# A change to a kernel

A Trainium2 kernel in Tile. Each change is traced through the code before it is run; then its result is given, and at the end why.

## The inputs

From the reference program:

~~~python
D_MODEL = 1024
BATCH = 1
SEQ = 256
DEPTH = 2
GRID_W = 64
CTX_LEN = 256
CHUNK = 64
GLA_HEADS = 4
GLA_DK = 64
GLA_DV = 128
GLA_GATE_RANK = 16
GLA_GATE_TAU = 16.0
ATT_Q_HEADS = 8
ATT_KV_HEADS = 2
ATT_HEAD_DIM = 64
ATT_GROUP = ATT_Q_HEADS // ATT_KV_HEADS
ROPE_AXIS_DIM = ATT_HEAD_DIM // 2
ROPE_THETA = 10000.0
Q_BLOCK = 128
HGRN_HEADS = 8
HGRN_DF = 128
HGRN_DV = D_MODEL // HGRN_HEADS
D_FF = ((8 * D_MODEL + 3 * 256 - 1) // (3 * 256)) * 256
EVEN_SIZES = (GLA_HEADS * GLA_DK, GLA_HEADS * GLA_DK, GLA_HEADS * GLA_DV, GLA_HEADS * GLA_DV, 2 * GLA_GATE_RANK,
              ATT_Q_HEADS * ATT_HEAD_DIM, ATT_KV_HEADS * ATT_HEAD_DIM, ATT_KV_HEADS * ATT_HEAD_DIM)
ODD_SIZES = (HGRN_HEADS * HGRN_DF,) * 3 + (HGRN_HEADS * HGRN_DV,) * 2
EVEN_MIX = GLA_HEADS * GLA_DV + ATT_Q_HEADS * ATT_HEAD_DIM
ODD_MIX = HGRN_HEADS * HGRN_DV
N_EVEN = (DEPTH + 1) // 2
N_ODD = DEPTH // 2
EPS = 1e-6
ADA_CHUNKS = 6
H_A = 8
Q_LORA = 256
KV_LORA = 128
NOPE_DIM = 64
def setup_inputs(seed=0):
    out = dict(first_inputs(seed))
    for name, value in second_inputs(seed + 1).items():
        if name != "x":
            out[name + "_2"] = value
    return out
def setup_inputs(seed=0):
    import zlib
    import numpy as np
    out = dict(_drawn_inputs(seed))
    spreads = {}
    factors = {'norm_post_mix': 3.748,
     'norm_pre_ffn': 3.39,
     'norm_post_ffn': 4.23,
     'gla_b_gate': 8.0,
     'gla_out_norm': 5.585,
     'att_q_norm': 8.0,
     'att_k_norm': 8.0,
     'hgrn_lower_bounds': 8.0,
     'hgrn_out_norm': 6.597,
     'norm1_g_2': 8.0,
     'norm2_g_2': 6.705,
     'mla_q_norm_g_2': 8.0,
     'mla_w_uq_2': 4.082,
     'mla_kv_norm_g_2': 8.0,
     'mla_qn_g_2': 8.0,
     'mla_kn_g_2': 8.0,
     's5_a_re_f_2': 64.0,
     's5_a_im_f_2': 59.496,
     's5_b_re_f_2': 64.0,
     's5_b_im_f_2': 64.0,
     's5_c_re_f_2': 64.0,
     's5_c_im_f_2': 64.0,
     's5_log_dt_f_2': 64.0,
     's5_a_re_b_2': 64.0,
     's5_a_im_b_2': 59.832,
     's5_b_re_b_2': 64.0,
     's5_b_im_b_2': 64.0,
     's5_c_re_b_2': 64.0,
     's5_c_im_b_2': 64.0,
     's5_log_dt_b_2': 64.0}
    for name, (base, spread) in spreads.items():
        noise = np.random.default_rng([zlib.crc32(name.encode()), seed]).standard_normal(out[name].shape)
        drawn = base * np.exp(spread * noise) if base else spread * noise
        out[name] = jnp.asarray(drawn.astype(out[name].dtype))
    for name, factor in factors.items():
        out[name] = (out[name] * factor).astype(out[name].dtype)
    return out
~~~

## The kernel

This version passes the check below. Parts that the changes do not touch are left out, as marked.

~~~python
from contextlib import ExitStack
import numpy as np
import concourse.bass as bass
import concourse.tile as tile
from concourse import mybir
F32 = mybir.dt.float32
F32R = mybir.dt.float32r
I32 = mybir.dt.int32
AF = mybir.ActivationFunctionType
ALU = mybir.AluOpType
AX = mybir.AxisListType
PSUM = bass.MemoryType.PSUM
P = 128
# ... lines 14 to 21 left out
PACK = (("cc1", (8, 2)), ("cc2", (8, 2)), ("ident", (128,)), ("selmod", (8,)), ("sel4", (1,)),
        ("hsel", (2,)), ("perm32", (128,)), ("perm16", (32,)), ("blk64", (128,)), ("gains1", (2, 4, 8)),
# ... lines 24 to 29 left out
def in_turn(streams):
    streams = list(streams)
    while streams:
        for g in list(streams):
            if next(g, True) is None:
                yield
            else:
                streams.remove(g)
class Squares:
    def __init__(self, K, N, kt, rows, tag):
        self.K, self.N, self.kt, self.rows, self.tag, self.k, self.ps = K, N, kt, rows, tag, 0, None
    def add(self, src):
# ... lines 42 to 45 left out
        sq = K.sm.tile([P, 512], F32, tag="sq", name=K.n("sq"), bufs=2)
        K.nc.scalar.activation(sq[:rows, :N], src, AF.Square)
        j = k % 4
        K.nc.tensor.matmul(self.ps[32 * j:32 * j + 32, :N], K.ones[:rows, :32], sq[:rows, :N], start=k < 4,
                           stop=k + 4 >= self.kt, skip_group_check=True)
    def rstd(self):
        K, nc, N = self.K, self.K.nc, self.N
        used = 32 * min(self.kt, 4)
        cp = K.sm.tile([P, 512], F32, tag="nt", name=K.n("cp"), bufs=3)
        nc.vector.tensor_copy(cp[:used, :N], self.ps[:used, :N])
        nt = N // P
        p2 = K.psum(self.tag)
        for t in range(nt):
            nc.tensor.matmul(p2[:, t:t + 1], cp[:used, t * P:(t + 1) * P], K.sel4[:used], start=True, stop=True)
        r = K.sm.tile([P, 4], F32, tag="rs", name=K.n("rs"))
        K.rstd_rows(p2[:, :nt], self.kt * self.rows, nt, r[:, :nt])
        bc = K.psum(self.tag)
        for t in range(nt):
            nc.tensor.matmul(bc[:, t * P:(t + 1) * P], r[:, t:t + 1].to_broadcast([P, P]), K.ident,
                             start=True, stop=True)
        return bc
class Kern:
    def __init__(self, tc, A, ctx, dbg=None):
# ... lines 69 to 72 left out
        self.wp = ep(name="wp", bufs=3)
        self.mp = ep(name="mp", bufs=2)
        self.dr = ep(name="dr", bufs=1, space=bass.MemoryType.DRAM)
        self.Xp = ep(name="Xp", bufs=2)
        self.sm = ep(name="sm", bufs=4)
        self.ps = ep(name="ps", bufs=1, space=PSUM)
# ... lines 79 to 89 left out
    def n(self, s):
        self.uid += 1
        return f"{s}_{self.uid}"
    BANKS = {"pm": 1, "pl": 3, "pa": 2, "pb": 2}
    def psum(self, tag):
        return self.ps.tile([P, 512], F32, tag=tag, name=self.n(tag), bufs=self.BANKS[tag])
# ... lines 96 to 112 left out
    def split(self, raw, nk, C, eng=0):
        nc = self.nc
        hi = self.wp.tile([P, nk, C], F32R, tag="hi", name=self.n("hi"), bufs=3)
# ... lines 116 to 120 left out
        mm = self.nc.tensor.matmul
# ... lines 122 to 127 left out
    def linear_fm(self, *a, **k):
        for _ in self.linear_steps(*a, **k):
            pass
    def linear_steps(self, Wd, X, N, consume, xoff=0, kx=0, first=0, tick=False, ends=False):
        nt, _, nk, M = Wd.shape
        ks = [(k, kx + k) for k in range(nk)]
        def weights(c):
            raw = self.wp.tile([P, nk, M], F32, tag="raw", name=self.n("raw"), bufs=4)
# ... lines 136 to 140 left out
        for c in range(tail):
# ... lines 142 to 151 left out
            yield
        if tail < nt:
            ws = [weights(c) for c in range(tail, nt)]
            pss = [self.psum("pl") for _ in ws]
# ... lines 156 to 159 left out
    def linear_tm(self, Wd, X, ntt, consume):
        mm = self.nc.tensor.matmul
        nch, parts, _, nk, C = Wd.shape
        last = parts * nk - 1
        for c in range(nch):
            pss = [self.psum(t) for t in ("pl", "pl", "pl", "pa")[:ntt]]
            for h in range(parts):
                raw = self.wp.tile([P, nk, C], F32, tag="raw", name=self.n("raw"), bufs=4)
# ... lines 168 to 189 left out
    def mods_group(self, s, W, l, g, out, b, pool, bufs):
        nc = self.nc
        ps = self.psum("pm")
        for k in range(KT):
            for h in range(2):
                raw = pool.tile([P, 1024], F32, tag="mraw", name=self.n("mraw"), bufs=bufs)
# ... lines 196 to 200 left out
        cp = self.sm.tile([P, 512], F32, tag="sq", name=self.n("modcp"), bufs=2)
        nc.scalar.copy(cp, ps)
        p2 = self.psum("pm")
        for q in range(4):
            nc.tensor.matmul(p2[:, q * 8:(q + 1) * 8], cp[:, q * P:(q + 1) * P], self.selmod, start=True, stop=True)
        nc.vector.tensor_tensor(
            out[:, :, 2 * g:2 * g + 2, :].rearrange("p v c (jl q) -> p v (c jl) q", q=4),
            p2[:, :32].rearrange("p (q v j) -> p v j q", q=4, v=2),
            b[:, 16 * g:16 * g + 16].rearrange("p (j q) -> p j q", q=4)[:, None, :, :].to_broadcast([P, 2, 4, 4]),
            ALU.add)
    def rstd_rows(self, ss_tok, n, width, out):
        v = self.nc.vector
        ms = self.sm.tile([P, width], F32, tag=f"ms{width}", name=self.n("ms"), bufs=3)
        v.tensor_scalar(ms, ss_tok, 1.0 / n, EPS, ALU.mult, ALU.add)
        y = self.sm.tile([P, width], F32, tag=f"ms{width}", name=self.n("ms"), bufs=3)
        v.tensor_scalar(y.bitcast(I32), ms.bitcast(I32), -0.5, float(0x5F3759DF), ALU.mult, ALU.add)
        t = self.sm.tile([P, width], F32, tag=f"ms{width}", name=self.n("ms"), bufs=3)
        for i in range(3):
            v.tensor_tensor(t, y, y, ALU.mult)
            v.scalar_tensor_tensor(t, t, -0.5, ms, ALU.mult, ALU.mult)
            v.scalar_tensor_tensor(out if i == 2 else y, t, 1.5, y, ALU.add, ALU.mult)
    def rms_bc(self, src, N, kt=KT, rows=P, tag="pa"):
# ... lines 223 to 226 left out
    def squares(self, segs):
        return [Squares(self, b - a, KT, P, tag) for (v, a, b), tag in zip(segs, ("pa", "pb"))]
    def vecA(self, scale, gain, tag):
        t = self.sm.tile([P, 2, KT], F32, tag="vecA", name=self.n("vecA"))
        self.nc.vector.scalar_tensor_tensor(t, scale, 1.0, gain[:, None, :].to_broadcast([P, 2, KT]),
                                            ALU.add, ALU.mult)
        return t
    def vecP(self, m, gain):
        t = self.sm.tile([P, 2, KT], F32, tag="vecA", name=self.n("vecP"))
        self.nc.vector.tensor_tensor(t, m, gain[:, None, :].to_broadcast([P, 2, KT]), ALU.mult)
# ... lines 237 to 241 left out
    def norm_tiles(self, N):
        return [self.Xp.tile([P, KT, N], F32R, tag="X", name=self.n("X")) for _ in range(2)]
# ... lines 244 to 252 left out
    def norm_parts(self, X, x, Av, shift, segs, accs):
        nc = self.nc
        hi, lo = X
        for (v, a, b), bc in zip(segs, [acc.rstd() for acc in accs]):
            n = b - a
            for k in range(KT):
                t = self.sm.tile([P, 512], F32, tag="nt", name=self.n("nt"), bufs=3)[:, :n]
# ... lines 260 to 267 left out
    def residual_rms(self, x, y, Pv, segs, accs):
        nc = self.nc
        new = self.squares(segs)
        for (v, a, b), bc, acc2 in zip(segs, [acc.rstd() for acc in accs], new):
            n = b - a
            for k in range(KT):
                t = self.sm.tile([P, 512], F32, tag="nt", name=self.n("nt"), bufs=3)[:, :n]
# ... lines 275 to 278 left out
    def gated_readout_rows(self, ps_o, h, gain, pool, ss):
        nc = self.nc
        sq = self.sm.tile([P, 512], F32, tag="sq", name=self.n("sq"), bufs=2)
        n = ps_o.shape[1]
        nc.scalar.activation(sq[:, :n], ps_o, AF.Square)
        for tt in range(n // P):
            nc.tensor.matmul(ss[:, 2 * tt + h:2 * tt + h + 1], sq[:, tt * P:(tt + 1) * P], self.ones[:, :1],
# ... lines 286 to 292 left out
    def even_mixer(self, X, mix):
        nc, A = self.nc, self.A
        mm = nc.tensor.matmul
# ... lines 296 to 300 left out
        zp = self.psum("pa")
        for tt in range(4):
            mm(zp[:32, tt * P:(tt + 1) * P], V[:, tt, 640:672], self.ident, start=True, stop=True)
# ... lines 304 to 309 left out
        for t in range(2):
            a = mix.tile([P, 2, 512], F32, tag="g4", name=self.n("gla_a"), bufs=8)
            ab = mix.tile([P, 2, 512], F32, tag="g4", name=self.n("gla_ab"), bufs=8)
            for d in range(2):
                lp = self.psum("pa")
# ... lines 315 to 323 left out
        K2 = [mix.tile([P, 2, 512], F32, tag="g4", name=self.n("K2"), bufs=8) for _ in range(2)]
        Q2 = [mix.tile([P, 2, 512], F32, tag="g4", name=self.n("Q2"), bufs=8) for _ in range(2)]
        qd = [mix.tile([P, 512], F32, tag="qd", name=self.n("qd"), bufs=2) for _ in range(2)]
# ... lines 327 to 329 left out
        ss = self.psum("pb")
        gains = self.even_gains
        def consume(i, ps, *_):
# ... lines 333 to 340 left out
            elif i < 9:
                sq = self.sm.tile([P, 512], F32, tag="sq", name=self.n("sq"), bufs=2)
                nc.scalar.activation(sq, ps, AF.Square)
                j = 8 if i == 4 else 2 * (i - 5)
                for tt in range(4):
                    mm(ss[:, 10 * tt + j:10 * tt + j + 2], sq[:, tt * P:(tt + 1) * P], self.hsel, start=True, stop=True)
# ... lines 347 to 352 left out
        tiles = self.linear_steps(A["ew_fm"], X, 512, consume)
        for _ in range(4):
            next(tiles)
        M = []
        gla = in_turn([self.gla(t, ga[t], K2[t], Q2[t], qd[t], V, sog, gains, M, mix) for t in range(2)])
        for _ in tiles:
            next(gla)
        M += [self.Xp.tile([P, KT, 512], F32R, tag="X", name=self.n("M")) for _ in range(2)]
        for _ in in_turn([gla, self.gqa(qa, kg, ss, V, M, mix)]):
# ... lines 362 to 368 left out
    def gla(self, t, a, K2, Q2, qd, V, sog, gains, M, mix):
        nc = self.nc
        mm = nc.tensor.matmul
# ... lines 372 to 376 left out
        for h in range(2):
            ps = self.psum("pa")
# ... lines 379 to 383 left out
        for lev in range(7):
# ... lines 385 to 392 left out
            for h in range(2):
                ps = self.psum("pa")
# ... lines 395 to 397 left out
                nc.vector.copy_predicated(S[:, h].rearrange("p (t i) -> p t i", t=4),
                                          self.masks[:, lev, None, :].to_broadcast([P, 4, P]),
# ... lines 400 to 402 left out
            t2 = mix.tile([P, 2, nb], F32, tag=f"tot{t}_{lev}", name=self.n("tot"))
# ... lines 404 to 406 left out
            yield
        S128 = g4("S128")
        for h in range(2):
            ps = self.psum("pa")
# ... lines 411 to 420 left out
        for h in range(2):
            ps = self.psum("pa")
# ... lines 423 to 429 left out
        yield
        ss = self.psum("pa")
        oS = []
        for h in range(2):
            po = self.psum("pa")
            vs = slice((2 * t + h) * P, (2 * t + h + 1) * P)
            for j in range(2):
                mm(po[:, 256:512], V[:, j, vs], S256[:, h, j * 256:(j + 1) * 256], start=j == 0, stop=False,
                   skip_group_check=True)
            for tt in (2, 3, 0, 1):
                o = po[:, tt * P:(tt + 1) * P]
# ... lines 441 to 443 left out
            self.dbg(f"gla_o{2 * t + h}", po)
            oS.append(self.gated_readout_rows(po, h, gains[:, 2:3], mix, ss))
        r = self.sm.tile([P, 8], F32, tag="rs16", name=self.n("rs"))
        self.rstd_rows(ss[:, :8], P, 8, r)
        for h in range(2):
            bc = self.psum("pa")
            for tt in range(4):
                mm(bc[:, tt * P:(tt + 1) * P], r[:, tt * 2 + h:tt * 2 + h + 1].to_broadcast([P, P]), self.ident,
# ... lines 452 to 460 left out
    def gqa(self, qa, kg, ss, V, M, mix):
        nc, A = self.nc, self.A
        mm = nc.tensor.matmul
        r = self.sm.tile([P, 4, 10], F32, tag="rs40", name=self.n("rs"), bufs=2)
        self.rstd_rows(ss[:, :40], 64, 40, r.rearrange("p t h -> p (t h)"))
        rq = self.sm.tile([P, 4, 10], F32, tag="rs40", name=self.n("rq"), bufs=2)
        nc.vector.tensor_scalar(rq, r, 0.125, None, ALU.mult)
        bc = self.psum("pb")
        for h in range(2):
            for tt in range(4):
                mm(bc[64 * h:64 * h + 64, tt * P:(tt + 1) * P], r[:, tt, 8 + h:9 + h].to_broadcast([P, 64]),
                   self.ident, start=True, stop=True, skip_group_check=True)
        nc.vector.tensor_tensor(kg, kg, bc, ALU.mult)
        kz = [mix.tile([P, 512], F32, tag=f"kz{h}", name=self.n("kz")) for h in range(2)]
        cs = mix.tile([P, 2, 256], F32, tag="rope", name=self.n("rope"))
        nc.sync.dma_start(cs, A["rope0"])
        def rope(x, outs):
            sw = self.psum("pb")
            mm(sw[:, :256], self.perm32, x, start=True, stop=True)
            t = self.sm.tile([P, 512], F32, tag="nt", name=self.n("nt"), bufs=3)
            nc.vector.tensor_tensor(t[:, :256], sw[:, :256], cs[:, 1], ALU.mult)
            nc.vector.tensor_tensor(x, x, cs[:, 0], ALU.mult)
            for o, rs in outs:
                nc.vector.tensor_tensor(o[rs], x[rs], t[rs, :256], ALU.add)
        for h in range(2):
            rs = slice(64 * h, 64 * h + 64)
            nc.gpsimd.memset(kz[h][64 - 64 * h:128 - 64 * h, :], 0.0)
            nc.gpsimd.tensor_copy(kz[h][rs, :256], kg[rs, :256])
        rope(kg[:, 256:512], [(kz[h][:, 256:512], slice(64 * h, 64 * h + 64)) for h in range(2)])
        for t in range(4):
            rope(qa[:, t, 256:512], [(qa[:, t, 256:512], slice(0, P))])
        yield
        def units():
            for t in range(4):
                yield from self.pair_units(
                    [(qa[:, t], kz[h], V, slice(512 + 64 * h, 576 + 64 * h),
                      lambda tt, t=t, h=h: rq[:, tt, 2 * t + h:2 * t + h + 1]) for h in range(2)],
                    lambda po, t=t: self.put_hl(po, M, 4 + t))
        yield from self.attend(units(), mix)
    def odd_mixer(self, X, mix):
# ... lines 501 to 523 left out
        def proj(p):
            al, ac, Kl, Kc, Q2 = g4("al"), g4("ac"), g4("Kl"), g4("Kc"), g4("Q2")
            q = mix.tile([P, 2, 256], F32, tag="q", name=self.n("q"), bufs=2)
            def consume(i, ps, *_):
                if i < 4:
                    h, d = i // 2, 1 - i % 2
                    hd = 2 * p + h
                    for neg in range(2):
                        s = self.sm.tile([P, 512], F32, tag="nt", name=self.n("sg"), bufs=3)
# ... lines 533 to 550 left out
        for p in range(2):
            for _ in self.hgrn_pair(p, *st.pop(p), V, sog, gain, mix):
                pass
            st[p + 2] = proj(p + 2)
        for _ in in_turn([self.hgrn_pair(p, *st.pop(p), V, sog, gain, mix) for p in (2, 3)]):
            pass
        self.dbg("hgrn_o", sog)
        M = [self.Xp.tile([P, KT, 256], F32R, tag="X", name=self.n("M")) for _ in range(2)]
# ... lines 559 to 562 left out
    def hgrn_pair(self, p, al, ac, Kl, Kc, Q2, q, V, sog, gain, mix):
        nc = self.nc
        mm = nc.tensor.matmul
# ... lines 566 to 571 left out
        ps = self.psum("pa")
# ... lines 573 to 581 left out
        for lev in range(8):
# ... lines 583 to 585 left out
            if lev < 7:
                KC = g2("KC").rearrange("p h n -> p (h n)")
                nc.scalar.copy(vw(KC, 0, [[2 * m, nb], [m, 2], [1, m]]), vw(Kl, 0, pat))
                ps = self.psum("pa")
# ... lines 590 to 592 left out
                nc.vector.copy_predicated(S.rearrange("p h (t i) -> p (h t) i", t=2),
                                          self.masks[:, lev, None, :].to_broadcast([P, 4, P]),
                                          ps.rearrange("p (t i) -> p t i", t=4))
                nc.vector.tensor_tensor(vw(Kl, 0, pat), vw(Kl, 0, pat), self.dyadic(m, DS, nb, tl, "k"), ALU.mult)
            else:
                S128 = g2("S128")
                ps = self.psum("pa")
# ... lines 600 to 616 left out
            yield
        ss = self.psum("pb")
        oS = []
        for h in range(2):
            ps = self.psum("pb")
# ... lines 622 to 628 left out
            po = self.psum("pa")
            vs = slice((2 * p + h) * P, (2 * p + h + 1) * P)
            for j in range(2):
                mm(po[:, :256], V[:, j, vs], S256[:, j * 256:(j + 1) * 256], start=j == 0, stop=False,
                   skip_group_check=True)
            for tt in range(2):
                ts = slice(tt * P, (tt + 1) * P)
                mm(po[:, ts], V[:, 2 + tt, vs], S[:, h, ts], start=False, stop=False, skip_group_check=True)
                mm(po[:, ts], V[:, 3 - tt, vs], S128[:, h, ts], start=False, stop=True, skip_group_check=True)
            oS.append(self.gated_readout_rows(po[:, :256], h, gain, mix, ss))
        r = self.sm.tile([P, 8], F32, tag="rs16", name=self.n("rs"))
        self.rstd_rows(ss[:, :4], P, 4, r[:, :4])
        for h in range(2):
            bc = self.psum("pb")
            for tt in range(2):
                mm(bc[:, tt * P:(tt + 1) * P], r[:, tt * 2 + h:tt * 2 + h + 1].to_broadcast([P, P]), self.ident,
# ... lines 645 to 648 left out
    def attend(self, units, mix):
        last = None
        for u in units:
# ... lines 652 to 655 left out
            yield
        self.attend_v(*last, mix)
    def attend_s(self, u, mix):
# ... lines 659 to 662 left out
        for tt in (2 * seg, 2 * seg + 1):
            ps = self.psum("pl")
            nc.tensor.matmul(ps[:, :nk], q[:, tt * P:(tt + 1) * P], k[:, :nk], start=True, stop=True)
            mx = self.sm.tile([P, 2], F32, tag="mx", name=self.n("mx"))
            nc.vector.tensor_reduce(mx[:, 0:1], ps[:, :nk], AX.X, ALU.max, negate=True)
            nc.vector.tensor_tensor(mx[:, 1:2], mx[:, 0:1], scale(tt), ALU.mult)
            Pm = mix.tile([P, 512], F32, tag="Pm", name=self.n("Pm"), bufs=4)
            sm = self.sm.tile([P, 2], F32, tag="smx", name=self.n("smx"))
            nc.scalar.activation(Pm[:, :nk], ps[:, :nk], AF.Exp, bias=mx[:, 1:2], scale=scale(tt),
                                 accum_out=sm[:, 0:1])
            nc.vector.reciprocal(sm[:, 1:2], sm[:, 0:1])
            nc.vector.tensor_scalar(Pm[:, :nk], Pm[:, :nk], sm[:, 1:2], None, ALU.mult)
            Ps.append(Pm)
        return Ps
    def attend_v(self, u, Ps, mix):
        nc = self.nc
        V, vcols, seg, o, after = u[2], u[3], u[4], u[6](), u[7]
        nk = (seg + 1) * 256
        for i in range(nk // 256):
            pt = self.psum("pl")
            for kk in range(2):
                for qt in range(2):
                    kb = 2 * i + kk
                    nc.tensor.transpose(pt[:, kk * 256 + qt * P:kk * 256 + qt * P + P],
                                        Ps[qt][:, kb * P:(kb + 1) * P], self.ident)
            PT = mix.tile([P, 512], F32, tag="PT", name=self.n("PT"), bufs=2)
            if i == 0:
                nc.scalar.copy(PT, pt)
            else:
                nc.vector.tensor_copy(PT, pt)
            for kk in range(2):
                kb = 2 * i + kk
                nc.tensor.matmul(o, V[:, kb, vcols], PT[:, kk * 256:(kk + 1) * 256], start=kb == 0,
                                 stop=kb == nk // P - 1, skip_group_check=True)
        if after is not None:
            after()
    def pair_units(self, heads, put, tag="pb"):
        hold = []
        def out(h, seg):
            if not hold:
                hold.append(self.psum(tag))
            return hold[0][64 * h:64 * h + 64, 256 * seg:256 * seg + 256]
        for h, (q, k, V, cols, scale) in enumerate(heads):
            for seg in range(2):
                yield (q, k, V, cols, seg, scale, lambda h=h, seg=seg: out(h, seg),
                       (lambda: put(hold[0])) if h == 1 and seg == 1 else None)
    def put_hl(self, src, M, i):
        nc = self.nc
        n = src.shape[1]
        nc.scalar.copy(M[0][:, i, :n], src)
        nc.vector.tensor_tensor(M[1][:, i, :n], src, f32(M[0][:, i, :n]), ALU.subtract)
    def scaled_hl(self, tiles, gain, bc, mix, tag):
        nc = self.nc
        kt = len(tiles)
        hi = mix.tile([P, kt, 512], F32R, tag=tag + "h", name=self.n(tag + "h"))
        lo = mix.tile([P, kt, 512], F32R, tag=tag + "l", name=self.n(tag + "l"))
        for k, t in enumerate(tiles):
            nc.vector.scalar_tensor_tensor(t, t, gain[:, k:k + 1], bc, ALU.mult, ALU.mult)
            nc.scalar.copy(hi[:, k], t)
            nc.vector.tensor_tensor(lo[:, k], t, f32(hi[:, k]), ALU.subtract)
        return hi, lo
    def mla_ret_mixer(self, X, mix):
        nc, A = self.nc, self.A
        mm = nc.tensor.matmul
        V2 = mix.tile([P, 4, 544], F32, tag="V2", name="V2")
        def put(c, tt, ps):
            nc.scalar.copy(V2[:, tt, c * 272:(c + 1) * 272], ps)
        gn = self.mla_gains
        cqs = [mix.tile([P, 512], F32, tag="cq", name=self.n("cq"), bufs=3) for _ in range(3)]
        def g8(name, rows=P):
            return mix.tile([rows, 4, 512], F32, tag="g8", name=self.n(name), bufs=5)
        rq, rk, srg = g8("rq"), g8("rk"), g8("srg")
        def consume(i, ps, *_):
            if i < 3:
                nc.scalar.copy(cqs[i], ps)
            elif i < 7:
                nc.scalar.copy(rq[:, i - 3], ps)
            elif i < 11:
                nc.scalar.mul(rk[:, i - 7], ps, 0.125)
            else:
                nc.scalar.activation(srg[:, i - 11], ps, AF.Silu)
        self.linear_fm(A["bw_fm"][:3], X, 512, consume)
        M = []
        mla = self.mla(cqs, V2, gn, M, mix)
        next(mla)
        self.linear_tm(A["bw_tm"], X, 4, put)
# ... lines 749 to 757 stand in the diff
        mm = nc.tensor.matmul
        bc = self.rms_bc(lambda k: cqs[k], 512, 2)
        cq = self.scaled_hl(cqs[:2], gn[:, 0:2], bc, mix, "cqn")
        bc = self.rms_bc(lambda k: cqs[2], 512, 1)
        ckv = self.scaled_hl(cqs[2:], gn[:, 2:3], bc, mix, "ckvn")
        Vm = mix.tile([P, 4, 512], F32, tag="Vm", name="Vm")
        raw = self.wp.tile([P, 1, 512], F32, tag="raw", name=self.n("raw"), bufs=4)
        nc.sync.dma_start(raw, A["mla_wv"])
        w = self.split(raw, 1, 512)
        for tt in range(4):
            ps = self.psum("pa")
            ts = slice(tt * P, (tt + 1) * P)
            mm(ps, ckv[0][:, 0, ts], w[0][:, 0], start=True, stop=False)
            mm(ps, ckv[0][:, 0, ts], w[1][:, 0], start=False, stop=False)
            mm(ps, ckv[1][:, 0, ts], w[0][:, 0], start=False, stop=True)
            nc.scalar.copy(Vm[:, tt], ps)
        yield
        kp = self.psum("pa")
        for tt in range(4):
            mm(kp[64:96, tt * P:(tt + 1) * P], V2[:, tt, 512:544], self.ident, start=True, stop=True,
               skip_group_check=True)
        sqk = [mix.tile([96, 512], F32, tag=f"sqk{i}", name=f"sqk{i}") for i in range(2)]
        for i in range(2):
            nc.scalar.activation(sqk[i][64:96], kp[64:96, :], AF.Square)
        krr = mix.tile([96, 512], F32, tag="krr", name="krr")
        cs = mix.tile([96, 2, 256], F32, tag="rope", name=self.n("rope"))
        nc.sync.dma_start(cs, A["rope1"])
        nc.scalar.activation(krr[64:96], kp[64:96, :], AF.Identity, scale=gn[64:96, 4:5])
        def rope(x):
            sw = self.psum("pa")
            mm(sw[64:96, :256], self.perm16[64:96, :], x[64:96], start=True, stop=True)
            t = self.sm.tile([P, 512], F32, tag="nt", name=self.n("nt"), bufs=3)
            nc.vector.tensor_tensor(t[64:96, :256], sw[64:96, :256], cs[64:96, 1], ALU.mult)
            nc.vector.tensor_tensor(x[64:96], x[64:96], cs[64:96, 0], ALU.mult)
            nc.vector.tensor_tensor(x[64:96], x[64:96], t[64:96, :256], ALU.add)
        rope(krr[:, 256:512])
        for g in range(2):
            q = mix.tile([96, 4, 512], F32, tag="g8", name=self.n("q"), bufs=5)
            K = mix.tile([96, 4, 512], F32, tag="g8", name=self.n("K"), bufs=5)
            ss = self.psum("pm")
            rq_ = self.wp.tile([P, 2, 4 * 96], F32, tag="raw", name=self.n("raw"), bufs=4)
            nc.sync.dma_start(rq_, A["mla_wq"][g])
            wq = self.split(rq_, 2, 384)
            rk_ = self.wp.tile([P, 1, 4 * 64], F32, tag="raw", name=self.n("raw"), bufs=4)
            nc.sync.dma_start(rk_, A["mla_wk"][g])
            wk = self.split(rk_, 1, 256)
            for j in range(4):
                ps = self.psum("pl")
                self.mm3(ps[:96, :], wq, cq, [(0, 0), (1, 1)], True, True, slice(96 * j, 96 * j + 96), slice(0, 512))
                sq = self.sm.tile([P, 512], F32, tag="sq", name=self.n("sq"), bufs=2)
                nc.scalar.activation(sq[:96], ps[:96, :], AF.Square)
                for tt in range(4):
                    mm(ss[:, 8 * tt + j:8 * tt + j + 1], sq[:96, tt * P:(tt + 1) * P], self.ones[:96, :1],
                       start=True, stop=True)
                nc.scalar.activation(q[:, j], ps[:96, :], AF.Identity, scale=gn[:96, 3:4])
                rope(q[:, j, 256:512])
                ps = self.psum("pl")
                self.mm3(ps[:64, :], wk, ckv, [(0, 0)], True, True, slice(64 * j, 64 * j + 64), slice(0, 512))
                nc.scalar.activation(sqk[j % 2][:64], ps[:64, :], AF.Square)
                for tt in range(4):
                    mm(ss[:, 8 * tt + 4 + j:8 * tt + 5 + j], sqk[j % 2][:, tt * P:(tt + 1) * P], self.ones[:96, :1],
                       start=True, stop=True)
                nc.scalar.activation(K[:64, j], ps[:64, :], AF.Identity, scale=gn[:64, 4:5])
            r = self.sm.tile([P, 4, 8], F32, tag="rs40", name=self.n("rs"), bufs=2)
            self.rstd_rows(ss[:, :32], 96, 32, r.rearrange("p t h -> p (t h)"))
            rs = self.sm.tile([P, 4, 4], F32, tag="rsq", name=self.n("rsq"), bufs=2)
            nc.vector.tensor_scalar(rs, r[:, :, 0:4], float(np.float32(96.0 ** -0.5)), None, ALU.mult)
            for j in range(4):
                bc = self.psum("pa")
                for tt in range(4):
                    mm(bc[:96, tt * P:(tt + 1) * P], r[:, tt, 4 + j:5 + j].to_broadcast([P, 96]), self.ident,
                       start=True, stop=True, skip_group_check=True)
                nc.vector.tensor_tensor(K[:64, j], K[:64, j], bc[:64, :], ALU.mult)
                nc.vector.tensor_tensor(K[64:96, j], krr[64:96], bc[64:96, :], ALU.mult)
            if g == 0:
                yield
            units = []
            for j2 in range(2):
                units += self.pair_units(
                    [(q[:, j], K[:, j], Vm, slice(256 * g + 64 * j, 256 * g + 64 * j + 64),
                      lambda tt, rs=rs, j=j: rs[:, tt, j:j + 1]) for j in (2 * j2, 2 * j2 + 1)],
                    lambda po, i=2 * g + j2: self.put_hl(po, M, i), "pa")
            yield from self.attend(units, mix)
    def retention(self, rq, rk, srg, V2, M, mix):
        nc, A = self.nc, self.A
        mm = nc.tensor.matmul
        raw = self.ret_lg
        x = mix.tile([P, 16], F32, tag="rt1", name="rt_x")
        nc.scalar.activation(x, raw, AF.Exp, scale=float(np.log(2.0)))
        lg = mix.tile([P, 16], F32, tag="rt2", name="rt_lg")
        nc.vector.tensor_scalar(lg, x, 1.0 / 14.0, 1.0 / 13.0, ALU.mult, ALU.add)
        for i in range(12, 0, -1):
            nc.vector.tensor_tensor(lg, lg, x, ALU.mult)
            nc.vector.tensor_scalar(lg, lg, 1.0 / i, None, ALU.add)
        nc.vector.scalar_tensor_tensor(lg, lg, -1.0, x, ALU.mult, ALU.mult)
        big = mix.tile([P, 16], F32, tag="rt3", name="rt_big")
        nc.scalar.activation(big, x, AF.Ln, scale=-1.0, bias=1.0)
        msk = mix.tile([P, 16], I32, tag="rt4", name="rt_msk")
        nc.vector.tensor_scalar(msk, x, 0.25, None, ALU.is_gt)
        nc.vector.copy_predicated(lg, msk, big)
        lgx = mix.tile([P, 2, 16], F32, tag="rt5", name="rt_lgx")
        nc.vector.tensor_scalar(lgx[:, 0], lg, 256.0, None, ALU.mult)
        nc.vector.tensor_scalar(lgx[:, 1], lg, -1.0, None, ALU.mult)
        dl = mix.tile([P, 3, 384], F32, tag="delta", name="delta")
        nc.sync.dma_start(dl[:, 0], A["delta"])
        nc.scalar.activation(dl[:, 1], dl[:, 0], AF.Relu)
        nc.scalar.activation(dl[:, 2], dl[:, 0], AF.Relu, scale=-1.0)
        cs = mix.tile([P, 2, 256], F32, tag="rope", name=self.n("rope"))
        nc.sync.dma_start(cs, A["rope2"])
        for w in (rq, rk):
            for t in range(4):
                xx = w[:, t, 256:512]
                sw = self.psum("pb")
                mm(sw[:, :256], self.perm32, xx, start=True, stop=True)
                tmp = self.sm.tile([P, 512], F32, tag="nt", name=self.n("nt"), bufs=3)
# ... lines 873 to 881 stand in the diff
                W = mix.tile([P, 2, 384], F32, tag="W", name=self.n("W"), bufs=2)
                W2 = mix.tile([P, 2, 384], F32, tag="W", name=self.n("W2"), bufs=2)
                f, b = slice(h, h + 1), slice(8 + h, 9 + h)
                nc.scalar.activation(W[:, 0], dl[:, 1], AF.Exp, scale=lg[:, f])
                nc.scalar.activation(W[:, 1], dl[:, 2], AF.Exp, scale=lg[:, b])
                nc.gpsimd.tensor_tensor(W[:, 0], W[:, 0], W[:, 1], ALU.mult)
                nc.scalar.activation(W2[:, 0], dl[:, 0], AF.Exp, scale=lg[:, f], bias=lgx[:, 0, f])
                nc.scalar.activation(W2[:, 1], dl[:, 0], AF.Exp, scale=lgx[:, 1, b], bias=lgx[:, 0, b])
                nc.gpsimd.tensor_tensor(W2[:, 0], W2[:, 0], W2[:, 1], ALU.add)
                for seg in range(2):
                    isl = slice(seg * 256, seg * 256 + 256)
                    o = po[r, isl]
                    jts = (0, 1) if seg == 0 else (2, 3, 0, 1)
                    for n, jp in enumerate((jts[i], jts[i + 1]) for i in range(0, len(jts), 2)):
                        ps = self.psum("pb")
                        for i, jt in enumerate(jp):
                            mm(ps[:, i * 256:(i + 1) * 256], rk[r, t, jt * P:(jt + 1) * P], rq[r, t, isl],
                               start=True, stop=True)
                        Sd = mix.tile([P, 2, 256], F32, tag="cq", name=self.n("Sd"), bufs=3)
                        w = W2 if seg == 1 and n == 1 else W
                        nc.vector.tensor_tensor(Sd, ps.rearrange("p (t i) -> p t i", t=2),
                                                vw(w, 128, [[-128, 2], [1, 256]]), ALU.mult)
# ... lines 904 to 927 stand in the diff
            self.put_hl(O[:, t], M, 4 + t)
    def s5_poles(self, pool, sc):
        nc, A = self.nc, self.A
        v, act = nc.vector, nc.scalar.activation
        cnt = [0]
        def t(dt=F32):
            cnt[0] += 1
            return pool.tile([P, 128], dt, tag=f"pp{cnt[0]}", name=self.n("pp"))
        def tt(a, b, op, out=None):
            o = t() if out is None else out
            v.tensor_tensor(o, a, b, op)
            return o
        def ts(a, s1, s2, o1, o2=ALU.bypass, out=None):
            o = t() if out is None else out
            v.tensor_scalar(o, a, s1, s2, o1, o2) if s2 is not None else v.tensor_scalar(o, a, s1, None, o1)
            return o
        par = pool.tile([P, 3, 128], F32, tag="par", name="s5par")
        nc.sync.dma_start(par, A["s5_par"])
        are, aim, ldt = par[:, 0], par[:, 1], par[:, 2]
        dt = ldt
        act(dt, ldt, AF.Exp)
        x = tt(dt, are, ALU.mult)
        y = tt(dt, aim, ALU.mult)
        e = t()
        act(e, x, AF.Exp)
        em = ts(x, 1.0 / 10, 1.0, ALU.mult, ALU.add)
        for i in range(9, 1, -1):
            tt(em, x, ALU.mult, em)
            ts(em, 1.0 / i, 1.0, ALU.mult, ALU.add, em)
        tt(em, x, ALU.mult, em)
        em2 = ts(e, -1.0, None, ALU.add)
        x2 = tt(x, x, ALU.mult)
        msk = t(I32)
        v.tensor_scalar(msk, x2, 0.09, None, ALU.is_gt)
        v.copy_predicated(em, msk, em2)
        k = ts(y, float(np.float32(1 / (2 * np.pi))), None, ALU.mult, out=x2)
        ts(k, 12582912.0, None, ALU.add, out=k)
        ts(k, -12582912.0, None, ALU.add, out=k)
        c1 = 6.28125
        c2 = float((np.float32(2 * np.pi - c1).view(np.int32) & np.int32(~0xFFF)).view(np.float32))
        c3 = float(np.float32(2 * np.pi - c1 - c2))
        for c in (c1, c2, c3):
            v.scalar_tensor_tensor(y, k, -c, y, ALU.mult, ALU.add)
        ts(y, 3.1415925, -3.1415925, ALU.min, ALU.max, y)
        sn, s2 = em2, t()
        act(sn, y, AF.Sin)
        act(s2, y, AF.Sin, scale=0.5)
        cm = tt(s2, s2, ALU.mult, s2)
        ts(cm, -2.0, None, ALU.mult, out=cm)
        co = ts(cm, 1.0, None, ALU.add, out=y)
        PG = pool.tile([P, 4, 9, 128], F32, tag="PG", name="PG")
        PW, G = [PG[:, i] for i in range(2)], [PG[:, 2 + i] for i in range(2)]
        tt(e, co, ALU.mult, PW[0][:, 1])
        tt(e, sn, ALU.mult, PW[1][:, 1])
        nr = tt(em, co, ALU.mult, em)
        tt(nr, cm, ALU.add, nr)
        ni = PW[1][:, 1]
        den = tt(are, are, ALU.mult, x)
        d2 = tt(aim, aim, ALU.mult, e)
        tt(den, d2, ALU.add, den)
        v.reciprocal(den, den)
        ph = [t(), t()]
        tt(nr, are, ALU.mult, ph[0])
        tt(ni, aim, ALU.mult, d2)
        tt(ph[0], d2, ALU.add, ph[0])
        tt(ph[0], den, ALU.mult, ph[0])
        tt(ni, are, ALU.mult, ph[1])
        tt(nr, aim, ALU.mult, d2)
        tt(ph[1], d2, ALU.subtract, ph[1])
        tt(ph[1], den, ALU.mult, ph[1])
        for i in range(2):
            v.memset(PW[i][:, 0], 1.0 - i)
        tm = pool.tile([P, 9, 128], F32, tag="tm", name="s5tm")
        def cmul(out, a, b, n):
            bb = [z[:, None, :].to_broadcast([P, n, 128]) for z in b]
            w = tm[:, :n]
            v.tensor_tensor(out[0], a[0], bb[0], ALU.mult)
            v.tensor_tensor(w, a[1], bb[1], ALU.mult)
            v.tensor_tensor(out[0], out[0], w, ALU.subtract)
            v.tensor_tensor(out[1], a[0], bb[1], ALU.mult)
# ... lines 1008 to 1012 left out
        lo, hi = slice(0, 64), slice(64, 128)
# ... lines 1014 to 1029 left out
    def s5_weights(self, pool, sc):
# ... lines 1031 to 1034 left out
        for ch in range(16):
# ... lines 1036 to 1038 left out
            BB, CA, CB = (w[:, o:o + 128].rearrange("p (d g h) -> p d g h", d=2, g=4) for o in (160, 288, 416))
            Dd = w[:, 544:560]
            kp = self.psum("pb")
            for d in range(2):
# ... lines 1043 to 1045 left out
                bs = [x[:, d, :4, None, :].to_broadcast([P, 4, 8, 16]) for x in (BA, BB)]
                Wt = [pool.tile([P, 4, 8, 16], F32, tag="Wt", name=self.n("Wt"), bufs=2) for _ in range(2)]
# ... lines 1048 to 1050 left out
                ps = self.psum("pa")
                for g in range(4):
                    nc.tensor.transpose(ps[:, g * P:(g + 1) * P], Wt[0][:, g].rearrange("p s h -> p (s h)"),
                                        self.ident)
# ... lines 1055 to 1059 left out
                cs = [x[:, d, :, None, :].to_broadcast([P, 4, 9, 16]) for x in (CA, CB)]
                Ec = [pool.tile([P, 4, 9, 16], F32, tag="Ec", name=self.n("Ec"), bufs=3) for _ in range(2)]
                for i in range(2):
                    nc.gpsimd.tensor_tensor(Ec[i], ff[i], cs[i], ALU.mult)
# ... lines 1064 to 1072 left out
                if d == 0:
                    yield
# ... lines 1075 to 1081 left out
            yield
    def s5_u(self, x, Av, shift, segs, sc, accs):
# ... lines 1084 to 1088 left out
        for (v, a, b), bc in zip(segs, bcs):
            for k in range(KT):
                t = self.sm.tile([P, 512], F32, tag="nt", name=self.n("nt"), bufs=3)[:, :b - a]
# ... lines 1092 to 1101 left out
    def s5(self, U, sc, wpool, mix):
        nc = self.nc
        mm = nc.tensor.matmul
# ... lines 1105 to 1113 left out
        py = [self.psum(t) for t in ("pl", "pl", "pl", "pb")]
        lo, hi = slice(0, 64), slice(64, 128)
        for q in range(16):
            w = weights(sc["wv"][q].rearrange("p g d n -> p g (d n)"), "wv")
            ps = self.psum("pa")
# ... lines 1119 to 1122 left out
            VT = self.sm.tile([P, 512], F32, tag="sq", name=self.n("VT"), bufs=2)
            nc.scalar.copy(VT, ps)
            ps = self.psum("pb")
            for i in range(2):
                for d in range(2):
                    nc.tensor.transpose(ps[:, (2 * d + i) * P:(2 * d + i + 1) * P],
                                        VT[:, (2 * i + d) * P:(2 * i + d + 1) * P], self.ident)
# ... lines 1130 to 1132 left out
            w = self.wp.tile([P, 8, 128], F32, tag="raw", name=self.n("wT"), bufs=4)
# ... lines 1134 to 1158 left out
        for i, (tt, (g0, g1)) in enumerate(zip(both, ((0, 18), (18, 64)))):
# ... lines 1160 to 1180 left out
        M = [self.Xp.tile([P, KT, LAT], F32R, tag="X", name=self.n("M")) for _ in range(2)]
        for hf in range(2):
            for b in range(2):
                ps = self.psum("pa")
                for t in range(4):
                    nc.tensor.transpose(ps[:, t * P:(t + 1) * P],
                                        G[:, 4 * b + t, 8 * hf:8 * hf + 8].rearrange("p q h -> p (q h)"), self.ident)
# ... lines 1188 to 1197 left out
    def ffn(self, X, N, Wu, Wd, kind, y, pool, hbufs=12, after=None, between=None):
# ... lines 1199 to 1201 left out
        for b, wd in enumerate(Wd):
# ... lines 1203 to 1205 left out
            def consume(i, ps, *_):
                if kind == "swiglu":
                    if i % 2 == 0:
                        s = self.sm.tile([P, 512], F32, tag="nt", name=self.n("sg"), bufs=3)
# ... lines 1210 to 1214 left out
                else:
                    s = self.sm.tile([P, 512], F32, tag="nt", name=self.n("sg"), bufs=3)
# ... lines 1217 to 1236 left out
def body(tc, A, out, dbg=None):
    with ExitStack() as ctx:
# ... lines 1239 to 1257 left out
        with tc.tile_pool(name="mix0", bufs=1) as mix:
            M = K.even_mixer(X, mix)
# ... lines 1260 to 1284 left out
        with tc.tile_pool(name="mix1", bufs=1) as mix:
# ... lines 1286 to 1288 left out
            M = K.odd_mixer(X, mix)
        with tc.tile_pool(name="in2", bufs=1) as xp:
# ... lines 1291 to 1295 left out
            with tc.tile_pool(name="ffn1", bufs=1) as fp:
# ... lines 1297 to 1306 left out
                accc = Squares(K, CTX, KT, P, "pb")
# ... lines 1308 to 1324 left out
def second(K, tc, xd, s2, sc, m0, X, out):
    nc, A = K.nc, K.A
    g = K.gains2
    with tc.tile_pool(name="mix2", bufs=1) as mix:
        M = K.mla_ret_mixer(X, mix)
        K.dbg("M2", M[0])
    with tc.tile_pool(name="s5w", bufs=1) as wpool:
# ... lines 1332 to 1359 left out
        with tc.tile_pool(name="mix3", bufs=1) as mix:
            M = K.s5(U, sc, wpool, mix)
    with tc.tile_pool(name="ffn3", bufs=1) as fp:
# ... lines 1363 to 1366 left out
        def glu(i, ps, *_):
            if i % 2 == 0:
                sg = K.sm.tile([P, 512], F32, tag="nt", name=K.n("sg"), bufs=3)
# ... lines 1370 to 1382 left out
        def after(k, *_):
# ... lines 1384 to 1390 left out
def _tiles(W, cols=None, rows=None):
    W = np.asarray(W)
    if rows is not None:
        W = W[rows]
    if cols is not None:
        W = W[:, cols]
# ... lines 1397 to 1400 left out
def prep(i):
    f = np.float32
    A = {}
    A["ident"] = np.eye(P, dtype=f)
# ... lines 1405 to 1415 left out
    A["hsel"] = hs
# ... lines 1417 to 1428 left out
    W = np.asarray(i["even_w_in"])[0]
# ... lines 1430 to 1453 left out
    W = np.asarray(i["odd_w_in"])[0]
# ... lines 1455 to 1476 left out
    W = np.asarray(i["w_in_2"])[0]
# ... lines 1478 to 1507 left out
    get = lambda n: np.stack([np.asarray(i[f"s5_{n}_{d}_2"])[0] for d in "fb"])
# ... lines 1509 to 1535 left out
    A["pack"] = np.concatenate([A.pop(n).reshape(P, -1) for n, _ in PACK], 1)
# ... lines 1537 to 1549 left out
~~~

## The check

Each version is built for the chip and then run in the instruction-level simulator with its race detector on. The run must end, and the outputs must be finite and agree with the reference within bounds. A version can fail by a data race, a semaphore race, a deadlock, NaN or inf, wrong values, a read of memory that it has not written, or a refusal by the build. The simulator fills memory that was never written with NaN and refuses most reads of bytes that still belong to an earlier tile. Tile gives a tile its slot at its first write; tiles of one tag take their slots in the order in which the code first writes them, while other ready work may be reordered; a deadlock over slots is found when the kernel is built.

## Change 1, to the kernel above

~~~diff
--- before.py
+++ after.py
@@ -749,9 +749,8 @@
         next(mla)
         self.linear_fm(A["bw_fm"][3:], X, 512, consume, first=3)
         M += [self.Xp.tile([P, KT, 512], F32R, tag="X", name=self.n("M")) for _ in range(2)]
-        for _ in mla:
+        for _ in in_turn([mla, self.retention(rq, rk, srg, V2, M, mix)]):
             pass
-        self.retention(rq, rk, srg, V2, M, mix)
         return M
     def mla(self, cqs, V2, gn, M, mix):
         nc, A = self.nc, self.A
@@ -873,9 +872,10 @@
                 nc.vector.tensor_tensor(tmp[:, :256], sw[:, :256], cs[:, 1], ALU.mult)
                 nc.vector.tensor_tensor(xx, xx, cs[:, 0], ALU.mult)
                 nc.vector.tensor_tensor(xx, xx, tmp[:, :256], ALU.add)
+        yield
         O = rq
         for t in range(4):
-            po = self.psum("pb")
+            po = self.psum("pm")
             for hh in range(2):
                 h = 2 * t + hh
                 r = slice(64 * hh, 64 * hh + 64)
@@ -904,24 +904,23 @@
                         for i, jt in enumerate(jp):
                             mm(o, V2[:, jt, 64 * h:64 * h + 64], Sd[:, i], start=n == 0 and i == 0,
                                stop=2 * n + i == len(jts) - 1, skip_group_check=True)
+                        yield
             nc.scalar.copy(O[:, t], po)
             mean = self.psum("pb")
             mm(mean, self.blk64, O[:, t], start=True, stop=True)
             nc.vector.tensor_tensor(O[:, t], O[:, t], mean, ALU.subtract)
-        p2 = self.psum("pb")
-        for t in range(4):
             sq = self.sm.tile([P, 512], F32, tag="sq", name=self.n("sq"), bufs=2)
             nc.scalar.activation(sq, O[:, t], AF.Square)
+            p2 = self.psum("pb")
             for tt in range(4):
-                mm(p2[:, tt * 8 + 2 * t:tt * 8 + 2 * t + 2], sq[:, tt * P:(tt + 1) * P], self.hsel, start=True, stop=True)
-        r = self.sm.tile([P, 4, 8], F32, tag="rs40", name=self.n("rs"), bufs=2)
-        self.rstd_rows(p2[:, :32], 64, 32, r.rearrange("p t h -> p (t h)"))
-        for t in range(4):
+                mm(p2[:, 2 * tt:2 * tt + 2], sq[:, tt * P:(tt + 1) * P], self.hsel, start=True, stop=True)
+            rs = self.sm.tile([P, 8], F32, tag="rs16", name=self.n("rs"))
+            self.rstd_rows(p2[:, :8], 64, 8, rs)
             bc = self.psum("pb")
             for h in range(2):
                 for tt in range(4):
                     mm(bc[64 * h:64 * h + 64, tt * P:(tt + 1) * P],
-                       r[:, tt, 2 * t + h:2 * t + h + 1].to_broadcast([P, 64]), self.ident, start=True, stop=True,
+                       rs[:, 2 * tt + h:2 * tt + h + 1].to_broadcast([P, 64]), self.ident, start=True, stop=True,
                        skip_group_check=True)
             nc.vector.tensor_tensor(O[:, t], O[:, t], bc, ALU.mult)
             nc.gpsimd.tensor_tensor(O[:, t], O[:, t], srg[:, t], ALU.mult)
~~~

### Trace

1. The hunks in the diff's order.
 - `mla_ret_mixer`: the `for _ in mla` loop followed by a plain call becomes `in_turn([mla, self.retention(...)])`. The two streams share the pool `mix` and the pools `sm` and `ps`.
 - `retention`, first `yield`: placed after the rotary loop over `rq` and `rk`, so the function is now a generator.
 - `po`: PSUM tag "pb" (2 banks) becomes "pm" (1 bank), which `mla` uses for `ss`.
 - A `yield` after each `Sd` group: 3 per head, 6 per `t`, 24 in all.
 - Normalisation: moves inside the `t` loop; `p2` uses columns 0..7, and `rs` is a `[P, 8]` tile, tag "rs16". `sq` now comes once per `t`, between parts of `mla`.

2. Trip order of `in_turn`. `next(mla)` has already run twice, which brings `mla` past its first `yield`, after `Vm`, to `if g == 0: yield`.
 - The second `next(mla)` runs `kp`, loads its `cs`, runs `rope(krr...)` and all of the g=0 preparation up to `if g == 0: yield`. Round 1: `mla` starts its first attention unit. `retention` then runs its decay constants, its own `cs` load and all eight rotary trips, up to the new `yield`.
 - Rounds 1 to 8: `mla` goes through eight attention units (2 pairs x 2 heads x 2 segments, one `yield` for each unit in `attend`). `retention` does six groups of t=0 in rounds 2 to 7, finishes t=0 and opens t=1 in round 8, and does another group in round 9.
 - Round 9: `mla` ends g=0 with `attend_v` and does the g=1 preparation: `q`, `K`, `ss`, four `rope(q[:, j, 256:512])`.
 - Lines 652 to 655 are left out, but however they place the S and V parts, g=1 follows all of g=0's units and round 1 of `retention`.

3. The bank of "pm". First writes in code order are ss(g=0), po(t=0), po(t=1), ss(g=1), po(t=2), po(t=3). Does ss(g=1) close a cycle with po(t=1) by itself?
 - po(t=1) is freed by `nc.scalar.copy(O[:, t], po)`, in `retention` round 14, later in the code than ss(g=1).
 - The work of t=1 itself that leads to that copy uses "pb", "cq" and "W". After its first `yield`, `mla` writes none of these tags; its `cqs` tiles are last needed before that.
 - Work that is ready may be moved ahead, so the copy can be reached. `sq` for t=1 comes only after it. This tag alone closes no cycle, provided `retention` can get started.

4. The normalisation numbers. `hsel` is `[P, 2]`, so for each `tt` the matmul fills `p2[:, 2 * tt:2 * tt + 2]`, and four `tt` fill columns 0..7.
 - `rstd_rows(p2[:, :8], 64, 8, rs)` reads exactly those eight columns.
 - `rs[:, 2 * tt + h:2 * tt + h + 1]` selects token tile `tt`, head `h`, which agrees with the former `[:, tt, 2t + h]`. `rs` is `[P, 8]`, as tag "rs16" has elsewhere.
 - `O = rq` is overwritten in column `t` after both heads of that `t` have been read. The values are sound.

5. Accumulation in `po`. Each head writes its own 64 partitions, and its two segments write columns 0..255 and 256..511 in turn.
 - The Trainium skill's PSUM page says `first_mm` clears written-bits for the whole bank on the quadrants touched. Seg 1 starts only after seg 0 has stopped in the code, and both write the same dependent tile; a later clear does not change finished data. The two heads sit in different quadrants.
 - The `yield`s do not alter this, since `mla` gets a different "pm" tile. Closed.

6. Tag "g8", five slots: `q` and `K` of g=0, `rq`, `rk`, `srg`, then `q` and `K` of g=1.
 - The last two need g=0's `q` and `K` to be released. Those are read only by `mla`'s g=0 work, not by `retention`.
 - `rq`, `rk` and `srg` keep three slots, as they had to before. Closed.

7. Tag "rope" in pool `mix`. In `mla`: `cs = mix.tile([96, 2, 256], F32, tag="rope", name=self.n("rope"))`. In `retention`: `cs = mix.tile([P, 2, 256], F32, tag="rope", name=self.n("rope"))`.
 - Neither gives `bufs`, and `second` opens the pool with `tc.tile_pool(name="mix2", bufs=1)`. One slot serves both tables.
 - Formerly every read of `mla`'s `cs` came before the load of `rope2`. Does that still hold? `mla`'s table is read in `rope`: `nc.vector.tensor_tensor(t[64:96, :256], sw[64:96, :256], cs[64:96, 1], ALU.mult)` and the next line. `rope(q[:, j, 256:512])` stands inside `for g in range(2)`, so there are four calls for g=0 (before round 1) and four for g=1 (round 9).
 - The load `nc.sync.dma_start(cs, A["rope2"])` is in round 1, before the g=1 calls. It needs the slot, which is freed only after the last g=1 read.
 - So the load must wait for work that comes later in the code. That is harmless only if g=1's four ropes can run without anything `retention` does after its load.

8. Can the g=1 ropes run ahead? Tag "nt" in `sm` has `bufs=3`.
 - `retention`'s rotary loop writes `tmp = self.sm.tile([P, 512], F32, tag="nt", ..., bufs=3)` eight times in round 1, each by `nc.vector.tensor_tensor(tmp[:, :256], sw[:, :256], cs[:, 1], ALU.mult)`.
 - `mla`'s g=1 `t` tiles carry the same tag and are first written in round 9, after those eight. First writes within a tag keep code order, so g=1's first `t` may be written only after `tmp` 1 to 8.
 - `tmp` 1 reads `cs[:, 1]` of `rope2`, so it waits for the load; the load waits for the slot of `mla`'s `cs`; that slot waits for g=1's reads; the first of those reads writes `t`, which is behind `tmp` 1. The cycle is closed, and free "nt" slots do not break it, because the order within the tag is what blocks.

9. Is there a second route, should "nt" order be set aside? Tag "sq" has `bufs=2`.
 - `retention`'s t=0 `sq` (round 8) precedes g=1's `sq` (round 9), and it needs `O[:, 0]`, hence `po`, hence rotated `rq` and `rk`, hence the same load.
 - g=1's `nc.scalar.activation(sq[:96], ps[:96, :], AF.Square)` is then blocked for j=0, 1 and 2, and each holds a "pl" bank. With all three banks held, the `ps` of K at j=2 and of q at j=3 get none, so `rope` for j=3 cannot read `cs`. The slot stays held.
 - "pm" agrees: ss(g=1) is behind po(t=0), which needs the rotated operands too.

10. Remaining places. "rs16" and "rs40" gain no cycle of their own. The `Xp` tiles `M` are made before the loop, and `retention` writes `M` columns 4 + t while `mla` writes 0..3. No new operand puts GpSimd on PSUM: `po` is read by ScalarE only.

11. Weighing. Arithmetic, bank contents and operand rules hold. The fault is the single "rope" slot: `retention`'s table load comes before the last four reads of `mla`'s table in the new order, while those reads are queued in tag "nt" behind tiles that need the load. It holds on every schedule and does not depend on timing. Forecast: the build finds a deadlock over slots.

Verdict before the run: it deadlocks (chance of passing: 3 in 100).

### Result

The version deadlocked.

~~~text
DeadlockException: Deadlock detected!
Tile mraw_2966_16320 (needed by I-16321, InstDMACopy from kernel.py::196) is waiting for a slot of tag 'mraw' of pool 'mp' (bufs=2); all of that tag's slots are held by mraw_2964_16312, mraw_2965_16316.
Tile rope_2553_14569 (needed by I-14570, InstDMACopy from kernel.py::865) is waiting for a slot of tag 'rope' of pool 'mix2' (bufs=1); all of that tag's slots are held by rope_2454_13861.
Tile W_2624_14786 (needed by I-14788, InstActivation from kernel.py::885) is waiting for a slot of tag 'W' of pool 'mix2' (bufs=2); all of that tag's slots are held by W2_2583_14651, W_2582_14650.
Tile hi_2889_15796 (needed by I-15798, InstTensorCopy from kernel.py::117) is waiting for a slot of tag 'hi' of pool 'wp' (bufs=3); all of that tag's slots are held by hi_2686_14992, hi_2689_14998, hi_2881_15731.
Tile pb_2558_14583 (needed by I-14584, InstMatmult from kernel.py::870) is waiting for a slot of tag 'pb' of pool 'ps' (bufs=2); all of that tag's slots are held by pb_2554_14571, pb_2556_14577.
Tile raw_2912_15998 (needed by I-15999, InstDMACopy from kernel.py::136) is waiting for a slot of tag 'raw' of pool 'wp' (bufs=4); all of that tag's slots are held by raw_2888_15794, raw_2894_15857, raw_2900_15920, raw_2906_15959.
Tile pl_2700_15052 (needed by I-15053, InstMatmult from kernel.py::125) is waiting for a slot of tag 'pl' of pool 'ps' (bufs=3); all of that tag's slots are held by pl_2691_15002, pl_2695_15022, pl_2696_15032.
If the tiles on a line above must be live at the same time, raise bufs= for their tag or give some of them another tag.
  line 1544, in kernel: with tile.TileContext(nc) as tc:
~~~

## Why change 1 failed

Another version passed the same check. Against the failing version:

~~~diff
--- before.py
+++ after.py
@@ -793,7 +793,7 @@
         for g in range(2):
             q = mix.tile([96, 4, 512], F32, tag="g8", name=self.n("q"), bufs=5)
             K = mix.tile([96, 4, 512], F32, tag="g8", name=self.n("K"), bufs=5)
-            ss = self.psum("pm")
+            ss = self.psum("pa")
             rq_ = self.wp.tile([P, 2, 4 * 96], F32, tag="raw", name=self.n("raw"), bufs=4)
             nc.sync.dma_start(rq_, A["mla_wq"][g])
             wq = self.split(rq_, 2, 384)
@@ -861,7 +861,7 @@
         nc.sync.dma_start(dl[:, 0], A["delta"])
         nc.scalar.activation(dl[:, 1], dl[:, 0], AF.Relu)
         nc.scalar.activation(dl[:, 2], dl[:, 0], AF.Relu, scale=-1.0)
-        cs = mix.tile([P, 2, 256], F32, tag="rope", name=self.n("rope"))
+        cs = mix.tile([P, 2, 256], F32, tag="rope_r", name=self.n("rope"))
         nc.sync.dma_start(cs, A["rope2"])
         for w in (rq, rk):
             for t in range(4):
~~~

Tag "rope" of pool `mix2` (`bufs=1`) serves both tables. `mla` reads its `cs` in `rope`, including `rope(q[:, j, 256:512])` for g=1. With `in_turn`, `retention` reaches `nc.sync.dma_start(cs, A["rope2"])` in round 1, while those g=1 calls come in round 9. The message shows it: rope_2553_14569 waits, rope_2454_13861 holds the slot.

The way back is the settled Tile rule that tiles of one tag are first written in code order. The g=1 `t` tiles (tag "nt") come after eight `tmp` tiles, and `tmp` needs the `rope2` table. That load waits for the slot, and the slot waits for the g=1 reads. The message prints no "nt" line, so this edge rests on the rule. Tag "sq" adds a like edge through `sq` of t=0.

Likely consequences: pb_2558_14583 is the third rotary `sw`, behind pb_2554_14571 and pb_2556_14577, whose readers need the table. W, "pl", "hi", "raw" and "mraw" pile up behind.

In the kernel before the change, `for _ in mla:` ended before `retention` was called, so every read of the first table preceded the load. The repair's `tag="rope_r"` gives the second table its own slot, which removes the cycle itself. The repair also moves `ss` from "pm" to "pa"; the message has no "pm" line, and the rename alone is not run.

On a chip. The build stops while the instructions are being ordered, so no program exists and nothing reaches a chip.

The trace in hindsight. The forecast was right, by the right cause: steps 7 and 8 decided it. Step 9 is false in that the q tiles of j=0, 1 and 2 each hold a "pl" bank; the `ps` of K at j=2 and of q at j=3 do get none, but they are not the first to go without. By the order of names in the code, pl_2691_15002, pl_2695_15022 and pl_2696_15032 are q at j=0, K at j=0 and q at j=1; pl_2700_15052, K at j=1, is the first to wait. The recounts of 3 groups per head, 24 in all, and of round 14 hold. Step 11's "last four reads" are four calls of `rope`, each with two reads of the table. Step 8's "nt" edge rests on the given order rule, not on a line of the message. The result settles step 7's doubt about the single slot. Step 9's route is a second path into the same "rope" fault; the passing version lacks that fault.

To carry over. When two generators that ran one after the other are interleaved, list each tag they share in a `bufs=1` pool, and check whether the first one's later reads come after the second one's first write. Then check whether another shared tag, written in code order, queues those reads behind work that needs that write.
